# A change to a kernel

A Trainium2 kernel in Tile. Each change is traced through the code before it is run; then its result is given, and at the end why.

## The inputs

From the reference program:

~~~python
D_MODEL = 2048
BATCH = 1
SEQ = 512
DEPTH = 1
CTX_LEN = 256
GRID_W = 64
HEAD_DIM = 128
ATT_W = (3 * D_MODEL) // 4
N_Q_HEADS = ATT_W // HEAD_DIM
N_KV_HEADS = 4
Q_PER_KV = N_Q_HEADS // N_KV_HEADS
KV_W = N_KV_HEADS * HEAD_DIM
FNET_W = D_MODEL // 4
N_FNET_GROUPS = 4
FNET_GROUP = FNET_W // N_FNET_GROUPS
ROPE_THETA = 10000.0
ROPE_AXIS_DIM = HEAD_DIM // 2
ROPE_NFREQ = ROPE_AXIS_DIM // 2
Q_BLOCK = 128
EPS = 1e-6
OFF_Q = 0
OFF_K = OFF_Q + ATT_W
OFF_V = OFF_K + KV_W
OFF_ZA = OFF_V + KV_W
OFF_UB = OFF_ZA + ATT_W
OFF_ZB = OFF_UB + FNET_W
OFF_GA = OFF_ZB + FNET_W
OFF_GB = OFF_GA + D_MODEL
IN_W = OFF_GB + D_MODEL
R_ZA = 0
R_UB = OFF_UB - OFF_ZA
R_ZB = OFF_ZB - OFF_ZA
R_GA = OFF_GA - OFF_ZA
R_GB = OFF_GB - OFF_ZA
kernel_name = "hybrid_gqa_fnet_gated_dit_block"
_drawn_inputs = setup_inputs
def setup_inputs(seed: int = 0) -> dict:
    key = jax.random.key(seed)
    ks = jax.random.split(key, 16)
    f32 = jnp.float32
    nrm = lambda k, shape, s: jax.random.normal(k, shape, f32) * s
    return {
        "x": nrm(ks[0], (BATCH, SEQ, D_MODEL), 1.0),
        "c": nrm(ks[1], (BATCH, D_MODEL), 1.0),
        "ctx": nrm(ks[2], (BATCH, CTX_LEN, D_MODEL), 1.0),
        "c_ctx": nrm(ks[3], (D_MODEL,), 1.0),
        "w_ada": nrm(ks[4], (DEPTH, D_MODEL, 3 * D_MODEL), D_MODEL ** -0.5),
        "b_ada": nrm(ks[5], (DEPTH, 3 * D_MODEL), 0.01),
        "norm_g": 1.0 + nrm(ks[6], (DEPTH, D_MODEL), 0.01),
        "w_in": nrm(ks[7], (DEPTH, D_MODEL, IN_W), D_MODEL ** -0.5),
        "q_norm_g": 1.0 + nrm(ks[8], (DEPTH, HEAD_DIM), 0.01),
        "k_norm_g": 1.0 + nrm(ks[9], (DEPTH, HEAD_DIM), 0.01),
        "w_proj_a": nrm(ks[10], (DEPTH, ATT_W, D_MODEL), ATT_W ** -0.5),
        "w_proj_b": nrm(ks[11], (DEPTH, FNET_W, D_MODEL), FNET_W ** -0.5),
        "w_out": nrm(ks[12], (DEPTH, D_MODEL, D_MODEL), D_MODEL ** -0.5),
        "final_g": 1.0 + nrm(ks[13], (D_MODEL,), 0.01),
    }
def setup_inputs(seed=0):
    import zlib
    import numpy as np
    out = dict(_drawn_inputs(seed))
    spreads = {}
    factors = {'ctx': 5.043,
     'b_ada': 8.0,
     'norm_g': 8.0,
     'q_norm_g': 8.0,
     'k_norm_g': 8.0,
     'final_g': 5.567}
    for name, (base, spread) in spreads.items():
        noise = np.random.default_rng([zlib.crc32(name.encode()), seed]).standard_normal(out[name].shape)
        drawn = base * np.exp(spread * noise) if base else spread * noise
        out[name] = __import__('jax').numpy.asarray(drawn.astype(out[name].dtype))
    for name, factor in factors.items():
        out[name] = (out[name] * factor).astype(out[name].dtype)
    return out
~~~

## The kernel

This version passes the check below. Parts that the changes do not touch are left out, as marked.

~~~python
from contextlib import ExitStack, nullcontext
import numpy as np
import concourse.bass as bass
import concourse.tile as tile
from concourse import mybir
from concourse._compat import with_exitstack
from concourse.masks import make_identity
F32 = mybir.dt.float32
F32R = mybir.dt.float32r
ACT = mybir.ActivationFunctionType
ALU = mybir.AluOpType
AX = mybir.AxisListType
PSUM = bass.MemoryType.PSUM
DRAM = bass.MemoryType.DRAM
P = 128
D = 2048
T = 512
C = 256
KK = D // P
HD = 128
NH = 12
NKV = 4
GQ = NH // NKV
NKEY = T + C
KT = NKEY // P
EPS = 1e-6
GRID = 64
THETA = 10000.0
# ... lines 29 to 35 stand in the diff
         + [(10, 2, 0, 4), (10, 2, 4, 2), (12, 2, 0, 4), (10, 2, 6, 2), (14, 2, 0, 4)] + [(12, 4, t, 2) for t in (4, 6)])
TURNS = {0: (0, 4, 1, 5, 2, 6, 3, 7), RAWS - 1: (0, 4, 1, 5, 2, 3, 6, 7)}
RAW = 4
HL, MORE_HL = 3, 2
FORMS = ("Z5", "S2", "S3", "S4")
CHAIN = ((0, 0), (0, 1), (1, 1), (1, 0))
PRODUCTS = (("P1", "A11", 0, "a"), ("Q5", "Z5", 1, "b"), ("P2", "A12", ((1, 0),), "a"), ("Q6", "S2", 2, "b"),
            ("P7", "S3", ((0, 0),), "c"), ("Q3", "S4", ((1, 1),), "b"), ("Q4", "A22", 3, "c"))
ONE_GROUP = ("P1", "Q5", "P2", "Q6", "P7", "Q3", "Q4")
OUT_GROUP = ("P1", "P2", "Q5", "Q6", "P7", "Q3", "Q4")
# ... lines 46 to 71 left out
def between(g, name, pc):
    f, ready = {"P1": ("Z5", True), "Q5": ("S3", True), "P2": ("S2", pc > 1), "Q6": ("S4", False),
                "P7": ("S4", True)}.get(name, (None, True))
    return [(f, pc % 2, ready)] if f and g == 0 and (pc > 1 or name == "P2") else []
XCH = [(0, 2), (2, 2), (4, 3), (7, 3), (10, 3), (13, 3)]
def start_pieces():
    off, r = 0, []
    for p in STEPS:
        cols = p[1] * p[3] * P
        r.append((off, cols) + p)
# ... lines 82 to 84 left out
def block_kernel(ctx, tc, xT, ctx_rows, ctx_toks, x, c_row, w_ss, w_gate, vecs, qkg, rope, dft_c, dft_s,
# ... lines 86 to 88 left out
    def region(name, side="left", **kw):
        st = ExitStack()
        return st, st.enter_context(tc.tile_pool(name=name, bufs=1, side=side, **kw))
# ... lines 92 to 106 left out
    b_d = dsc.tile([2, P, 2, T], F32, name="b_d")
    g_d = dsc.tile([2, 2, 4, P, 1024], F32, name="g_d")
    yb_d = dsc.tile([2, 4, P, 1024], F32, name="yb_d")
    pss, ps = region("ps", None, space=PSUM)
# ... lines 111 to 115 left out
    def slot(pool, shape, dt=F32):
        n = turns[pool] = turns.get(pool, -1) + 1
# ... lines 118 to 126 left out
    def split_from(src, hi, lo):
        first = nc.scalar.activation(hi, src, ACT.Copy)
        return first, nc.vector.tensor_tensor(lo, src, hi.bitcast(F32), op=ALU.subtract)
    todo, ahead = [], []
    chain, left = [], [0] * 4
    raw_pools, hl_pools = [(wp, RAW, "raw", RAW)], [wp] * HL
    class Piece:
        def __init__(self, key, parts, cols, n, kind="wp", stage=None, pc=0, nxt=None, dst=None, off=False):
            self.key, self.parts, self.cols, self.n, self.kind = key, parts, cols, n, kind
            self.stage, self.pc, self.nxt, self.dst = stage, pc, nxt, dst
            self.raws, self.out, self.aside, self.off = [], None, False, off
    def stream(key, src, *a, **k):
        todo.append(Piece(key, src if isinstance(src, list) else [src], *a, **k))
    def start_load():
        e = todo[0]
        if callable(e):
            if e():
                todo.pop(0)
                return True
            return False
        used = [p for a in ahead for p, _ in a.raws]
        free = [p for p in raw_pools for _ in range(p[1] - used.count(p))]
        if len(e.parts) > len(free) or e.stage == 0 and (not chain or left[e.pc]):
            return False
        todo.pop(0)
        for p, src in zip(free, e.parts):
            raw = p[0].tile([P, 1024], F32, tag=p[2], bufs=p[3], name=uid("wr"))[:, : e.cols]
            asked[0] = asks[0].dma_start(raw if len(src.shape) == 2 else raw.rearrange("p (i j c) -> p i j c", i=4, j=2), src)
            e.raws.append((p, raw))
# ... lines 156 to 158 left out
        ahead.append(e)
        return True
    may, asks, asked = [0], [nc.sync], [None]
    def load_more():
        while todo and len(ahead) < 8 and may[0] and start_load():
# ... lines 164 to 171 left out
    def hl_tiles():
        hl_pools.append(hl_pools.pop(0))
# ... lines 174 to 181 left out
    def split_piece(e):
        if e.out is not None or e.kind == "raw":
            return
        raws = [r for _, r in e.raws]
        src = raws.pop(0) if e.stage is None else chain[e.pc]
        for r in raws:
            nc.vector.tensor_tensor(src, src, r, op=ALU.add)
        if e.off:
            with ExitStack() as line:
                if e.key[1] in DIFF_IN_LINE:
                    line.enter_context(tc.issue_after(split_of[-2][1].ins))
                nc.vector.tensor_tensor(src, chain[e.pc], src, op=ALU.subtract)
        hi, lo = e.dst() if e.dst else hl_tiles()
        if isinstance(hi, Halves):
            for k in range(2):
                last_split.append(split_from(src[:, 512 * k : 512 * k + 512].rearrange("p (a c) -> p a c", a=2),
                                             hi.parts[k], lo.parts[k]))
        else:
            hi, lo = hi[:, : e.cols], lo[:, : e.cols]
            with ExitStack() as line:
                if in_line:
                    for i in last_split[-1]:
                        line.enter_context(tc.issue_after(i.ins))
                last_split.append(split_from(src, hi, lo))
        split_of.append(last_split[-1])
        if e.nxt is not None:
            nc.gpsimd.dma_start(chain[e.pc], e.nxt, accum_op=ALU.add)
        if e.stage == 3:
            left[e.pc] = 0
        r = lambda t: t if isinstance(t, Halves) else t.rearrange("p (n m) -> p n m", n=e.n)
        e.out = (r(hi), r(lo))
    def get(key):
        load_more()
        turn = [e for e in ahead if not e.aside]
        assert turn[0].key == key, (turn[0].key, key)
        for e in turn[: min(look[0], len(hl_pools))]:
            if e is turn[0] or e.key[0] != "V":
                split_piece(e)
        load_more()
        e = turn[0]
        ahead.remove(e)
        free.extend(p[0::2] for p, _ in e.raws if p in retired)
        return e.raws[0][1] if e.kind == "raw" else e.out
    def get_aside(key):
        while not any(e.key == key for e in ahead):
            assert start_load(), key
        e = next(e for e in ahead if e.key == key)
        ahead.remove(e)
        free.extend(p[0::2] for p, _ in e.raws if p in retired)
        load_more()
        return e.raws[0][1]
# ... lines 233 to 235 left out
    def take(shape, dt=F32, pool=None):
        p = next((p for p in free if p[0] is pool), free[0])
# ... lines 238 to 241 left out
    def give(*ts):
        free.extend(home.pop(id(t))[0] for t in ts)
    def mm3(o, ah, al, bh, bl, start, stop, cont=False):
        nc.tensor.matmul(o, ah, bh, start=start, stop=False, skip_group_check=cont)
        nc.tensor.matmul(o, ah, bl, start=False, stop=False, skip_group_check=cont)
        nc.tensor.matmul(o, al, bh, start=False, stop=stop, skip_group_check=cont)
# ... lines 248 to 256 left out
    nc.sync.dma_start(small, vecs)
    cvt, bada, ng = small[:, : 2 * KK], small[:, 2 * KK : 5 * KK], small[:, 5 * KK :]
    bsc1 = const.tile([P, KK], F32, name="bsc1")
    nc.vector.tensor_scalar(bsc1, bada[:, KK : 2 * KK], 1.0, None, op0=ALU.add)
    shift = const.tile([P, KK, 2], F32, name="shift")
    gain = const.tile([P, KK, 2], F32, name="gain")
    gcol = const.tile([P, KK], F32, name="gcol")
    gparts = const.tile([P, 2 * KK], F32, name="gparts")
    pairs = []
# ... lines 266 to 275 stand in the diff
        new = [take((1024,), F32R) for _ in range(2)]
        kept.setdefault(key, []).extend(new)
        return new
    class BranchWeights:
        def __init__(self, n):
            self.chunks = A_CHUNKS[n]
        def __getitem__(self, i):
            return w_pab[self.chunks[i[1]], 3 * i[0] + i[2]]
    def stream_product(name, g, w, by_dve, pieces=4):
        what = next(p[2] for p in PRODUCTS if p[0] == name)
        for pc in range(pieces):
            key = (name, g, pc)
            part = lambda i: w[CHAIN[i][0], CHAIN[i][1], pc]
            r = (pc + CHAIN_FROM.get(g, 0)) % 4
            if isinstance(what, tuple) and name == "P7" and g >= BRANCH_A:
                stream(key, [p7_d[g - BRANCH_A, pc]], 1024, 2, pc=r)
            elif isinstance(what, tuple):
                off = name == "P7"
                stream(key, [w[a, b, pc] for a, b in what], 1024, 2, pc=r, nxt=part(3) if off else None, off=off)
            else:
                stream(key, [part(what)] if what in by_dve else [], 1024, 2, stage=what, pc=r,
# ... lines 297 to 299 left out
    def stream_keys(g):
        stream(("K", g), flat(k_d[g]), NKEY, KT, "raw")
        stream(("V", g), flat(v_d[g]), NKEY, KT, dst=lambda: tiles(g))
# ... lines 303 to 306 left out
    for g in range(LAST + 1):
        for name in ONE_GROUP:
            if (g, name) == (LAST, "Q4"):
                stream_keys(0)
            if g == KV:
                f = CTX_FORMS.index(next(f for n, f, _, _ in PRODUCTS if n == name))
                stream(("cf", name), cf_d[:, :, f].rearrange("i p j c -> p i j c"), 1024, 8, dst=ctx_tiles)
            stream_product(name, g, w_g[g], BY_DVE_GATES)
            for pc in range(4):
                p = context_piece(g, name, pc)
                if p:
                    src, cols = (ctx_toks[p[1]], 1024) if p[0] == "cn" else (ctx_rows[p[1]], 4 * C)
                    stream(p, src, cols, 1, "raw")
                    todo.insert(len(todo) - 4 + pc, todo.pop())
            for pc in range(4):
                if (g, name, pc) in GATE_AT:
                    q = GATE_AT[g, name, pc]
                    stream(("gate", q), w_gate[q], 1024, 1, "raw")
                    e = todo.pop()
                    at = next(i for i, x in enumerate(todo) if x.key == (name, g, pc))
                    todo.insert(at + 1, e)
    for i in range(2):
        stream(("b", i), flat(b_d[i]), 1024, 2, dst=lambda: tiles("b"))
    q = NGATE
    for n, j in enumerate(CHUNKS):
        for pc in BRANCH_B:
            stream(("pab", j, pc), w_pab[j, pc], 1024, 2)
        for keys in (False, True):
            while q < 2 * KK and (GATE_STEPS[q - NGATE] < 12 * n + 9 or keys and n + 1 == NKV):
                stream(("gate", q), w_gate[q], 1024, 1, "raw")
# ... lines 337 to 339 left out
                stream_keys(n + 1)
    for n in range(2):
        for name in BRANCH_GROUP:
            stream_product(name, BRANCH_A + n, BranchWeights(n), (), 3)
    for name in OUT_GROUP:
        stream_product(name, 8, w_o[1], BY_DVE_OUT)
    for name in ONE_GROUP:
        stream_product(name, 9, w_o[0], BY_DVE_OUT)
    pst, ppool = region("part", "right")
# ... lines 349 to 355 stand in the diff
        with ExitStack() as line:
            if last_load[0] is not None and q is nc.sync:
                line.enter_context(tc.issue_after(last_load[0]))
            ins = q.dma_start(*a).ins
        if q is nc.sync:
            last_load[0] = ins
    def load_x(n):
        a, n = XCH[n]
        ask(nc.sync, xt[:, a : a + n, :], xT[:, a : a + n, :])
    def load_start():
# ... lines 366 to 369 left out
        last_load[0] = asked[0].ins
    def wada_load(kb):
        r = []
        for h in range(2):
            r.append(pap.tile([P, 8, 256], F32, tag="wada", bufs=4, name=uid("wa")))
# ... lines 375 to 378 left out
    for _ in range(2):
# ... lines 380 to 382 left out
    load_x(1)
    c2 = pap.tile([P, KK, 32], F32, name="c2")
    nc.vector.memset(c2, 0.0)
    rt = pap.tile([P, 1], F32, name="rt")
    ce = pap.tile([P, 2 * KK], F32, name="ce")
    with tc.issue_after(nc.scalar.activation(ce, cvt, ACT.Exp, scale=-1.0).ins):
        nc.scalar.activation(rt, ones[:, 0:1], ACT.Sqrt)
    nc.vector.tensor_scalar(ce, ce, 1.0, None, op0=ALU.add)
    nc.vector.reciprocal(ce, ce)
# ... lines 392 to 404 stand in the diff
    sq = [hm_tile([P, 2, T], F32, name=uid("sq")) for _ in range(KK // 2)]
    total = sq[0][:, 0, :]
    def squares(a, n):
        for q in range(a, a + n):
            v = sq[q // 2][:, q % 2, :]
            nc.scalar.activation(v, xt[:, q, :], ACT.Square)
            if q:
                nc.vector.tensor_tensor(total, total, v, op=ALU.add)
    two = [ps.tile([P, 512], F32, tag="b2", bufs=2, name=uid("pd")) for _ in range(2)]
    wacc = two[1][:, 256:]
    def warm(n):
        for _ in range(n):
            nc.tensor.matmul(wacc, ones, pick[:, 0:2, :].rearrange("p t c -> p (t c)"), start=True, stop=True)
    def matvec(kb, h):
        acc, w = two[kb % 2][:, :256], wada[kb][h]
        for k in range(8):
            j, n = k % 4, 8 * h + k
            nc.tensor.matmul(acc[32 * j : 32 * j + 32], c2[:, n, :], w[:, k, :], start=n < 4, stop=n >= KK - 4)
    o_of, sp_of = {}, {}
    def modulate(kb):
        for h in range(2):
            matvec(kb, h)
        o = o_of[kb] = pap.tile([P, 256], F32, tag="ada_o", bufs=2, name=uid("ado"))
        wada.pop(kb)
        return nc.scalar.copy(o, two[kb % 2][:, :256])
# ... lines 430 to 432 left out
    def columns(kb):
        sp = two[kb % 2][:, 256:]
        turned(sp, o_of.pop(kb))
        r = pap.tile([P, 2, 2], F32, tag="ada_r", bufs=2, name=uid("adr"))
        nc.vector.tensor_reduce(r, sp.rearrange("p (h g r) -> p h r g", h=2, g=4)[:, :, 0:2, :], axis=AX.X, op=ALU.add)
        nc.vector.tensor_scalar(gain[:, kb, :], r[:, 1, :], bsc1[:, kb : kb + 1], ng[:, kb : kb + 1],
                                op0=ALU.add, op1=ALU.mult)
        last = nc.vector.tensor_scalar(shift[:, kb, :], r[:, 0, :], bada[:, kb : kb + 1], None, op0=ALU.add)
        if kb < RAWS:
            nc.scalar.copy(sf[:, kb, 0:1], shift[:, kb, 0:1])
        return last
    start_raw = {}
    def shift_sums(kb):
        w, cacc = [t[:, i : i + 256] for t, n in start_raw.pop(kb) for i in range(0, n, 256)], two[kb % 2][:, 256:]
        for j in range(4):
            nc.tensor.matmul(cacc[32 * j : 32 * j + 32], sf[:, kb, :], w[j], start=True, stop=True)
        if kb == 0:
            nc.scalar.copy(csum, cacc)
        else:
            nc.vector.tensor_tensor(csum, cacc, csum, op=ALU.add)
    def shift_columns():
        sp = two[(RAWS - 1) % 2][:, 256:]
        turned(sp, csum)
        nc.scalar.copy(corr.rearrange("p (j i) -> p i j", j=4), sp.rearrange("p (i j r) -> p i j r", i=2, j=4)[:, :, :, 0])
    norm_acc = []
    def norm_sum():
        acc = bank3()
        norm_acc.append(acc)
        nc.tensor.matmul(acc, ones, total, start=True, stop=True)
        for t in range(4):
            k = slice(32 * t, 32 * t + 32)
            nc.scalar.activation(root[k], acc[k, t * P : t * P + P], ACT.Sqrt, bias=eps_t[k, 0:1], scale=1.0 / D)
        nc.vector.reciprocal(root, root)
    def norm_spread():
        acc = norm_acc[0]
        for t in range(4):
            nc.tensor.matmul(acc[:, t * P : t * P + P], pick[:, t, :], root, start=True, stop=True)
        return nc.scalar.copy(rx, acc)
    def rows_of(kb):
        if kb % 2 == 0:
            pairs.append([hm_tile([P, 2, T], F32R, name=uid(n)) for n in ("hh", "hl")])
# ... lines 474 to 479 left out
    def make_h(kb):
        if kb >= RAWS and hhi[kb] is None:
            rows_of(kb)
        v = xt[:, kb, :]
        nc.vector.scalar_tensor_tensor(v, v, gain[:, kb, 0:1], rx, op0=ALU.mult, op1=ALU.mult)
        act = nc.scalar.activation(hhi[kb], v, ACT.Identity, bias=shift[:, kb, 0:1])
        return nc.vector.scalar_tensor_tensor(hlo[kb], v, shift[:, kb, 0:1], hhi[kb].bitcast(F32),
                                              op0=ALU.add, op1=ALU.subtract), act
    def form_row(j):
        a, b = xt[:, j, :], xt[:, j + 8, :]
        h, i = divmod(j, 4)
        d = pap.tile([P, 1], F32, tag="d", bufs=2, name=uid("d"))
# ... lines 492 to 503 stand in the diff
        sums_u = [bank() for _ in range(4)]
        for p in start_pieces():
            kb, nk, t, nt = p[2:]
            if (kb, t) == (KK - 4, 4):
                yield 0
            raw = ahead[0].raws
            wh, wl = get(("start", p))
            if kb < RAWS:
                start_raw.setdefault(kb, []).append((raw[0][1], nt * P))
# ... lines 513 to 515 left out
            elif nt == 8:
                order = [order[i] for i in TURNS.get(kb, TURNS[0])]
            for tile in order:
                for i, k in tile:
                    whole_sum = t + i < 4
                    if not whole_sum and k == 0:
                        acc = bank3()
                    elif whole_sum:
                        acc = sums_u[t + i]
                    c = slice(P * i, P * i + P)
                    mm3(acc, wh[:, k, c], wl[:, k, c], hhi[kb + k], hlo[kb + k],
                        k == 0 and (not whole_sum or kb in (0, RAWS)), k == nk - 1, cont=whole_sum and kb not in (0, RAWS))
                if k == nk - 1 and (not whole_sum or kb + nk in (RAWS, KK)):
                    keep(t + i, acc, kb, nk)
                yield 3
    work = start_work()
    def some(n):
        for _ in range(n):
            next(work)
    def behind(ins):
        line = ExitStack()
# ... lines 537 to 544 stand in the diff
            load_more()
        may[0] = 0
    with tc.manual_schedule(engines={mybir.EngineType.PE}):
        warm(7)
        ins = modulate(0)
        with behind((ins, columns(0))):
            split_next()
        warm(5)
        ins = make_raw(0)
        with behind(ins):
            for _ in range(2):
                split_next()
            squares(*XCH[0])
        for kb in range(RAWS):
            if kb + 2 == RAWS:
                load_x(RAWS)
# ... lines 561 to 566 stand in the diff
            shift_sums(kb)
            copied = modulate(kb + 1)
            some(1 if kb == 0 else 2)
            with behind((copied, columns(kb + 1))):
                if kb:
                    split_next()
            if kb + 1 < RAWS:
# ... lines 574 to 591 stand in the diff
        ins = make_h(RAWS)
# ... lines 593 to 598 stand in the diff
        some(2)
        with behind((columns(6),)):
            spread_rows(6, 7)
        some(1)
        modulate(7)
# ... lines 604 to 615 stand in the diff
                    split_next()
                if kb == 6:
                    spread_rows(0, 1, 2, 3)
                for k in (kb, kb + 1):
                    if k >= 8:
                        form_row(k - 8)
                    if k - 6 < RAWS:
                        make_h(k - 6)
                if kb == KK - 2:
                    split_next()
                    split_next()
            ask_more(ins[1], 8)
            for k in (kb + 2, kb + 3):
                if k < KK:
                    wada[k] = wada_load(k)
            if kb == 6:
                some(8)
                for k in (8, 9):
                    modulate(k)
                    some(1)
                    columns(k)
# ... lines 637 to 642 stand in the diff
                modulate(kb + 3)
                some(1 if kb == 8 else 2)
                columns(kb + 2)
# ... lines 646 to 678 stand in the diff
    def channels(g):
        ah = fnp.tile([P, 4, 256], F32R, tag="ah", bufs=2, name=uid("ah"))
        al = fnp.tile([P, 4, 256], F32R, tag="al", bufs=2, name=uid("al"))
        for m2 in range(2):
            acc = bank()
            for i in range(2):
                mt = 2 * m2 + i
                s = slice(mt * P, (mt + 1) * P)
                mm3(acc[:, 256 * i : 256 * i + 256], uh[:, g, s], ul[:, g, s], fch[:, 0, :], fch[:, 1, :], True, True)
            split_from(acc.rearrange("p (i n) -> p i n", i=2), ah[:, 2 * m2 : 2 * m2 + 2, :], al[:, 2 * m2 : 2 * m2 + 2, :])
        AH[g] = ah, al
    def positions(g):
        ah, al = AH.pop(g)
        acc = bank()
        for e in range(2):
            o = acc[:, 256 * e : 256 * e + 256]
            n = slice(256 * e, 256 * e + 256)
# ... lines 696 to 702 stand in the diff
                                       alt(part[:, 4 + g, :]), op0=ALU.mult, op1=ALU.mult)
    def gate_b(g):
        z = part[:, 4 + g, :]
        e = fnp.tile([P, T], F32, tag="sil", bufs=1, name=uid("e"))
        nc.scalar.activation(e, z, ACT.Sigmoid)
        nc.vector.tensor_tensor(z, z, e, op=ALU.mult)
    channels(0)
    channels(1)
    for g in range(4):
# ... lines 712 to 715 left out
    ordered.close()
    fn.close()
    for i in range(2):
        nc.gpsimd.dma_start(b_d[i], part[:, 4 + 2 * i : 6 + 2 * i, :])
    pst.close()
    pss.close()
# ... lines 722 to 724 left out
    evs, evp = region("evp", "right", reuse_waits="tile")
    new_ev = lambda: evp.tile([P, 2, 512], F32, tag="ev", bufs=4, name=uid("ev"))
    qzs, qzp = region("qzp", "right", reuse_waits="tile")
    pgs, psp = region("psp", None, space=PSUM, reuse_waits="tile")
# ... lines 729 to 731 left out
    def make_form(f, h):
        whole[f, h] = src = whole.pop(("S3" if f == "S2" else "S2", h))
# ... lines 734 to 742 left out
    def split_form(src):
        pair_of = []
        for _ in range(2):
            i = turn_fm[0] % KK if turn_fm[0] < KK else (2, 3, 0, 1)[turn_fm[0] % 4]
            turn_fm[0] += 1
            pair_of.append(slot_tile((fms[i], f"s{i}"), (4, 256), F32R))
        hi, lo = pair_of
        split_from(src, hi, lo)
# ... lines 751 to 766 left out
    def after(n, f):
        later.append((tick[0] + n, f))
    def job():
        tick[0] += 1
        due = next((x for x in later if x[0] <= tick[0]), None)
# ... lines 772 to 774 left out
        elif jobs:
            jobs.pop(0)()
    class Banks:
        def __init__(self):
            self.b = [pair("x") for _ in range(2)]
        def __getitem__(self, i):
            return self.b[i[1]][i[0], 0, i[2]]
    class Group:
        def __init__(self, g, forms, new, done, tags, last=None, pieces=4):
            self.g, self.forms, self.new, self.done, self.tags, self.last = g, forms, new, done, tags, last
            self.acc, self.V, self.more, self.pieces = {}, None, None, pieces
        def mm(self, a, form, j, t, w, start, stop, cont=False):
            s = slice(t * P, (t + 1) * P)
            ah, al = self.forms[form][j]
            mm3(a[:, t, :], ah[:, s], al[:, s], w[0][:, j % 2, :], w[1][:, j % 2, :],
                start, stop, cont)
        def run(self, name):
            for _ in self.steps(name):
                pass
        def steps(self, name):
            form, which = next((f, c) for n, f, _, c in PRODUCTS if n == name)
            if name == "Q3" and self.g >= BRANCH_A:
                which = "d"
            start = which not in self.acc
            if start:
                self.acc[which] = Banks() if self.last and which == "c" else pair(self.tags[which])
            a = self.acc[which]
# ... lines 802 to 806 left out
            for pc in range(self.pieces):
                w = get((name, self.g, pc))
# ... lines 809 to 823 left out
                if p:
                    (context_squares if p[0] == "cn" else context_row)(p[1], get(p))
                q = None if self.last else GATE_AT.get((self.g, name, pc))
                if q is not None:
                    use_gate(q, get(("gate", q)), last_split[-1][1])
# ... lines 829 to 839 left out
            elif name == "Q6":
# ... lines 841 to 843 left out
                if self.g >= BRANCH_A:
                    sub(self.X, self.V, self.acc["c"])
# ... lines 846 to 871 left out
        def finish(self, a, form):
            w = []
            for t in range(2):
                for j in range(8):
                    if len(w) <= j // 2:
                        w.append(get(("Q4", self.g, j // 2)))
# ... lines 878 to 881 left out
    def gate_done(half, c, v, t):
        t = new_ev() if t is None else t
# ... lines 884 to 938 left out
    class Context:
        def __init__(self):
            self.acc, self.e = pair("y"), flat(new_ev())
# ... lines 942 to 944 left out
        def begin(self, name):
            self.f = get(("cf", name))
            if name == "Q5":
                nc.sync.dma_start(self.K.rearrange("p (h d) -> p h d", h=4), qkg[:, 2:3, :].broadcast_to([P, 4, HD]))
        def products(self, name, which, pc, w, start):
            a = self.acc[:, 1 if which == "b" else 0, :]
            for k in range(2):
                j = 2 * pc + k
                fh, fl = (f.parts[j // 4][:, j % 4 // 2, P * (j % 2) : P * (j % 2) + P] for f in self.f)
                mm3(a, fh, fl, w[0][:, k, :], w[1][:, k, :], start and pc == 0 and k == 0, pc == 3 and k == 1,
                    cont=not start)
        def end(self, name, which):
            a = self.acc[:, 1 if which == "b" else 0, :]
# ... lines 958 to 990 left out
    def context_squares(i, raw):
        nc.scalar.activation(raw, raw, ACT.Square, accum_out=sums[:, i : i + 1])
    def context_norm():
# ... lines 994 to 996 left out
        with tc.issue_after(last_split[-1][1].ins):
            for b in range(2):
                nc.vector.tensor_scalar(diag[:, b, :], ident, ss[:, b : b + 1], None, op0=ALU.mult)
    def context_spread():
        acc = pair("y")[:, 0, :C]
        for b in range(2):
            nc.tensor.matmul(acc[:, b * P : b * P + P], ones, diag[:, b, :], start=True, stop=True)
        nc.scalar.copy(crs, acc)
    def context_row(i, raw):
        t, raw, line = cparts, raw.rearrange("p (b s c) -> p b s c", b=4, s=2), last_split[-1][1].ins
        a11, a21, a12, a22, s3, s2, s4 = (t[:, f] for f in range(7))
        for j in range(2):
            for q in range(2):
                kb = 2 * i + j + 8 * q
                with tc.issue_after(line):
                    nc.vector.scalar_tensor_tensor(t[:, 2 * q : 2 * q + 2, j, :], raw[:, 2 * q + j], gain[:, kb, 1:2],
# ... lines 1013 to 1033 left out
    def use_gate(q, w, line):
        with tc.issue_after(line.ins):
# ... lines 1036 to 1045 left out
    def get_keys(g):
        raw = get(("K", g))
        tk = next_wide() if g else flat(pair("x"))
        for t in range(KT):
            nc.tensor.transpose(tk[:, t * P : (t + 1) * P], raw[:, t * P : (t + 1) * P], ident)
        keys = tiles(g)
        split_from(tk[:, :NKEY], *(w[:, :NKEY] for w in keys))
        kv[g] = tuple(keys) + get(("V", g))
    def turn_queries(h, tq):
        for t in range(4):
            nc.tensor.transpose(tq[:, t * P : (t + 1) * P], qz[h][:, 0, t, :], ident)
        qs[h] = take((2, T), F32R)
        split_from(tq, qs[h][:, 0, :], qs[h][:, 1, :])
    load_rotations(qkg[:, 0:2, :])
    for g, kind in enumerate(KINDS):
        if g == 3:
            jobs += [lambda: None] * 12 + [context_norm, lambda: None, lambda: None, context_spread]
        elif g == KV:
            while jobs:
                job()
            assert not any(p[2] == "raw1" for e in ahead for p, _ in e.raws)
        elif g == KV + 1:
            qzs.close()
            gvs, gvp = region("gvp", "right", reuse_waits="tile")
            hl_pools += range(MORE_HL)
        group = Group(g, forms, new_ev, {"qz": qz_done, "kv": kv_done, "gate": gate_done}[kind], {"a": "x", "b": "y", "c": "x"})
        if g == KV:
            group.more = Context()
        for name in ONE_GROUP:
            if (g, name) in ((0, "Q4"), (KV + 1, "P1")):
                assert not any(p[2] == "raw0" for e in ahead for p, _ in e.raws)
# ... lines 1077 to 1079 left out
            if (g, name) == (0, "P7"):
                raw_pools.remove((rp, 1, "raw0", 1))
            if (g, name) == (0, "Q5"):
                hl_pools += range(MORE_HL)
            elif (g, name) == (0, "P2"):
                with tc.issue_after(last_split[-1][1].ins):
# ... lines 1086 to 1088 left out
            elif (g, name) == (KV, "Q5"):
                with tc.issue_after(last_split[-1][1].ins):
                    rotations(1.0)
            elif (g, name) == (KV - 1, "Q3"):
                raw_pools.remove((rp, 1, "raw1", 1))
                hl_pools[:] = [p for p in hl_pools if not isinstance(p, int)]
            elif (g, name) == (KV + 1, "Q6"):
                raw_pools += [(rp, 1, "raw1", 1), (gvp, 2, "raw", 2)]
            elif (g, name) == (LAST, "P7"):
                raw_pools.remove((gvp, 2, "raw", 2))
# ... lines 1099 to 1102 left out
            elif (g, name) == (LAST, "Q4"):
                hl_pools[:] = [p for p in hl_pools if not isinstance(p, int)]
                get_keys(0)
                jobs.append(lambda: turn_queries(0, pair("y")[:, 0, :]))
            group.run(name)
    gvs.close()
    evs.close()
    free += [(hm, f"s{(9 + i) % KK}") for i in range(KK)]
    ats_, atp = region("atp", "right", reuse_waits="tile")
    pgs.close()
# ... lines 1113 to 1118 left out
    assert not any(p[0] is gvp for e in ahead for p, _ in e.raws)
    todo_gb, gb = [(j, h) for j in CHUNKS for h in range(2)], {}
    left[:] = [1] * 4
    def load_gb():
        if todo_gb:
            j, h = todo_gb.pop(0)
# ... lines 1125 to 1127 left out
    def filler():
        bsl = []
        for i in range(2):
            hi, lo = get(("b", i))
            bsl += [(hi[:, n, :], lo[:, n, :]) for n in range(2)]
        load_gb()
        for j in CHUNKS:
            w = [get(("pab", j, pc)) for pc in BRANCH_B]
            for t in range(4):
# ... lines 1137 to 1139 left out
                acc = fill_acc
                s = slice(t * P, t * P + P)
                for k in range(4):
                    hi, lo = bsl[k]
                    mm3(acc, hi[:, s], lo[:, s], w[k // 2][0][:, k % 2, :], w[k // 2][1][:, k % 2, :], k == 0, k == 3)
                    if k < 3:
                        yield
                nc.vector.tensor_tensor(y[:, t % 2, :], acc, y[:, t % 2, :], op=ALU.mult)
# ... lines 1148 to 1155 left out
        give(*kept.pop("b"))
    fl = filler()
    def fill(n):
        for _ in range(n):
            next(fl, None)
# ... lines 1161 to 1165 left out
    def scores(i):
# ... lines 1167 to 1171 left out
        m = 512 if sc is not wide[1] else 256
        for a, b in ((0, m), (m, NKEY)):
            mm3(sc[:, a:b], qh, ql, kh[:, a:b], kl[:, a:b], True, True)
# ... lines 1175 to 1178 left out
        if t == 3:
            give(qs.pop(h))
# ... lines 1181 to 1186 left out
    def turn(i):
        p = probs.pop(i)
# ... lines 1189 to 1194 left out
        split_from(tp[:, :NKEY].rearrange("p (k q) -> p k q", k=KT), *(w[:, :, c] for w in pts[i // 2]))
        give(p)
    def values(half):
        h, second = divmod(half, 2)
        vh, vl = kv[h // GQ][2:]
        pth, ptl = pts.pop(half)
        av = b1()
        for k in range(KT):
            mm3(av[:, :256], vh[:, k, :], vl[:, k, :], pth[:, k, :], ptl[:, k, :], k == 0, k == KT - 1)
        for t in range(2):
            nc.tensor.transpose(av[:, 256 + t * P : 256 + (t + 1) * P], qz[h][:, 1, 2 * second + t, :], ident)
        if second:
            give(qz.pop(h))
            if h % GQ == GQ - 1:
                give(*kept.pop(h // GQ))
        pc, k = divmod(h, 2)
        if k == 0 and not second:
            AT[pc] = take((2, T))
# ... lines 1213 to 1216 left out
        if pc < 3:
            if not second:
# ... lines 1219 to 1221 left out
                split_from(at, A1[pc][:, 0, k, :], A1[pc][:, 1, k, :])
# ... lines 1223 to 1227 left out
        if pc not in A2 and (second or h == NH - 1):
            A2[pc] = [take((2, T), F32R) for _ in range(2)]
            bheld["A12", pc - 3] = A2[pc]
        if h == NH - 1:
            split_from(at, *(w[:, k, c] for w in A2[pc]))
        elif second:
            split_from(AT[pc][:, k, :], *(w[:, k, :] for w in A2[pc]))
# ... lines 1235 to 1240 left out
    def branch_form(name, q, src):
        t = take((2, 2, 256), F32R)
        bheld[name, q] = [t]
        split_from(src, t[:, 0], t[:, 1])
# ... lines 1245 to 1262 left out
    ga, merged, raws = {}, {}, {}
# ... lines 1264 to 1268 left out
    def branch_done(n, half, c, v, t):
        j = A_CHUNKS[n][c]
        t = take((2, 512)) if t is None else t
        w = ga.pop((half, j))
# ... lines 1273 to 1287 left out
    def turn_merged(j, half):
        m, tp = merged.pop((j, half)), pair(6)
# ... lines 1290 to 1294 left out
        raws.setdefault(j, [None, None])[half] = r = take((4, 256))
        nc.scalar.copy(r.rearrange("p (b k) c -> p b (k c)", b=2), tp)
    def weight_sum(n):
# ... lines 1298 to 1301 left out
        summed.append((t, lambda: nc.gpsimd.dma_start(t, part(2), accum_op=ALU.add),
                       lambda: nc.gpsimd.dma_start(p7_d[i, pc], t)))
    summed = []
    more_raw = [(p, 1, t, 1) for p, t in (free.pop(), free.pop())]
    raw_pools += more_raw
# ... lines 1307 to 1309 left out
    for i in range(NSTEP + 3):
# ... lines 1311 to 1331 left out
        if 13 <= i < 31:
# ... lines 1333 to 1337 left out
            if step == 2:
                give(summed.pop()[0])
        if i == 3:
            with tc.issue_after(maxima[0].ins), tc.issue_after(maxima[1].ins):
# ... lines 1342 to 1344 left out
        if i == 33:
            for p in more_raw:
                raw_pools.remove(p)
                retired.append(p)
                if not any(r is p for a in ahead for r, _ in a.raws):
                    free.append(p[0::2])
        if i in GATE_STEPS:
            n = NGATE + GATE_STEPS.index(i)
            use_gate(n, get_aside(("gate", n)), maxima[0])
            if n == 2 * KK - 1:
                raw_pools.append((rp, 1, "raw0", 1))
        for q, name in {43: [(0, "Z5"), (0, "S3")], 44: [(0, "S2")], 45: [(0, "S4")], 47: [(1, "Z5")], 48: [(1, "S3")],
                        49: [(1, "S2"), (1, "S4")]}.get(i, ()):
            branch_forms(q, name)
        if i == NSTEP - 1:
            a_groups.append(a_group(0))
            first = a_groups[0].steps("P1")
        if NSTEP > i - 2 >= NSTEP - 3:
            next(first)
            next(first)
    ats_.close()
# ... lines 1366 to 1372 left out
    def form(name, h):
        (a11, a21), (a12, a22) = raws[h], raws.get(h + 2, (None, None))
# ... lines 1375 to 1390 left out
        split_from(src, hi, lo)
# ... lines 1392 to 1403 left out
    for _ in first:
        pass
    a_groups.append(a_group(1))
    for n, group in enumerate(a_groups):
        for name in BRANCH_GROUP[1 - n :]:
# ... lines 1409 to 1428 left out
            if n:
                for f in A_FORM[name]:
                    for q in range(3):
                        give(*bheld.pop((f, q), ()))
# ... lines 1433 to 1440 left out
    def finish_chunk(half, j):
        t = o[half, j]
        with tc.issue_after(last_split[-1][0].ins), tc.issue_after(last_split[-1][1].ins):
# ... lines 1444 to 1451 left out
    def out_done(half, j, v, t):
        if (half, j) == (0, 1):
# ... lines 1454 to 1457 left out
            with tc.manual_schedule(engines={mybir.EngineType.DVE, mybir.EngineType.Activation}):
# ... lines 1459 to 1463 left out
                r[0].root()
# ... lines 1465 to 1470 left out
                r[1].root()
# ... lines 1472 to 1479 left out
        t = new_o() if t is None else t
# ... lines 1481 to 1486 left out
    class Rms:
# ... lines 1488 to 1496 left out
        def scale_part(self, j, parts):
            v, r = o[self.t // 2, j][:, self.t % 2, :], self.r[:, 1:2]
            for c, _ in parts:
                nc.scalar.mul(v[:, c], v[:, c], r)
                nc.sync.dma_start(out[self.t * P : (self.t + 1) * P, 512 * j + c.start : 512 * j + c.stop], v[:, c])
        def root(self):
# ... lines 1503 to 1514 left out
    def last(Y, a, t):
# ... lines 1516 to 1520 left out
        with tc.manual_schedule(engines={mybir.EngineType.DVE, mybir.EngineType.Activation}):
# ... lines 1522 to 1528 left out
            else:
                r.add()
                r.root()
# ... lines 1532 to 1539 left out
    def free_form(name):
        for h in range(2):
            give(*held.pop((name, h)))
    last_y[:] = [1, 1]
    more = (free.pop(0), free.pop(0))
    hl_pools.append(more)
# ... lines 1546 to 1549 left out
    for name in ONE_GROUP:
# ... lines 1551 to 1555 left out
        if name in ("P7", "Q3"):
            in_line.append(True)
            hl_pools.insert(0, (free.pop(0), free.pop(0)))
            look[0] += 1
        last_group.run(name)
        free_form(next(f for n, f, _, _ in PRODUCTS if n == name))
# ... lines 1562 to 1565 left out
def _constants():
    pos = np.arange(T)
# ... lines 1568 to 1572 left out
    cos = np.stack([cos, cos], axis=2).reshape(T, HD)
    sin = np.stack([-sin, sin], axis=2).reshape(T, HD)
# ... lines 1575 to 1577 left out
    f = np.concatenate([np.arange(0, T, 2), np.arange(1, T, 2)])
    a = 2 * np.pi * (np.outer(np.arange(T // 2), f) % T) / T
    dft_s = np.stack([np.cos(a), np.sin(a)]).reshape(2, 2, P, T).transpose(2, 0, 1, 3).reshape(P, 2, 2 * T).astype(np.float32)
    return np.ascontiguousarray(rope), np.ascontiguousarray(dft_c), np.ascontiguousarray(dft_s)
def _layout(x, c, ctx, c_ctx, w_ada, b_ada, norm_g, w_in, q_norm_g, k_norm_g, w_proj_a, w_proj_b, w_out, final_g):
# ... lines 1583 to 1585 left out
    col = lambda v: np.asarray(v).reshape(KK, P).T
    rope, dft_c, dft_s = _constants()
    d = {}
    d["xT"] = A(x.T.reshape(KK, P, T).transpose(1, 0, 2))
    d["ctx_rows"] = A(ctx.T.reshape(2, 4, 2, P, C).transpose(1, 3, 0, 2, 4).reshape(4, P, 4 * C))
# ... lines 1591 to 1602 left out
    d["rope"], d["dft_c"], d["dft_s"] = rope, dft_c, dft_s
    w3 = w_in.reshape(KK, P, IN_W)
    cols = lambda kb, nk, o, n: w3[kb : kb + nk, :, o : o + n].transpose(1, 0, 2)
    d["w_start"] = A(np.concatenate(
        [np.concatenate([cols(kb, nk, o, P) for o in START[t : t + nt]], axis=2).reshape(-1)
         for _, _, kb, nk, t, nt in start_pieces()]))
# ... lines 1609 to 1619 left out
def kernel(**inputs):
# ... lines 1621 to 1624 left out
    aps = {k: nc.dram_tensor(f"in_{k}", v.shape, mybir.dt.from_np(v.dtype), kind="ExternalInput").ap()
           for k, v in arrays.items()}
    out = nc.dram_tensor("out_y", (T, D), F32, kind="ExternalOutput").ap()
# ... lines 1628 to 1630 left out
    return r.results[0]["out_y"].reshape(1, T, D)
~~~

## The check

Each version is built for the chip and then run in the instruction-level simulator with its race detector on. The run must end, and the outputs must be finite and agree with the reference within bounds. A version can fail by a data race, a semaphore race, a deadlock, NaN or inf, wrong values, a read of memory that it has not written, or a refusal by the build. The simulator fills memory that was never written with NaN and refuses most reads of bytes that still belong to an earlier tile. Tile gives a tile its slot at its first write; tiles of one tag take their slots in the order in which the code first writes them, while other ready work may be reordered; a deadlock over slots is found when the kernel is built. The race detector takes semaphore waits and drains, with what follows from them, as order. Queue order serves between TensorE's matmuls and transposes, except in the row-tile case below; on another engine it does not order a compute instruction's write after an earlier compute instruction's read, whatever the distance. It also counts as data races, when nothing orders them, two engines on one PSUM bank and 32-partition quadrant, reads included; two matmuls from different row tiles of one tiling mode into one bank and quadrant; and two Pool instructions in which different Q7 cores both read or both write the same 16 partitions, the cores being counted from each operand's start partition. A wait on an engine's compute instruction covers its earlier compute instructions. Most reads of SBUF or PSUM bytes last written under another tensor's name are refused, padding included.

## Change 1, to the kernel above

~~~diff
--- before.py
+++ after.py
@@ -29,7 +29,6 @@
 O_Q, O_K, O_V, O_ZA, O_UB, O_ZB, O_GA, O_GB, IN_W = 0, 1536, 2048, 2560, 4096, 4608, 5120, 7168, 9216
 START = [O_UB + P * i for i in range(4)] + [O_ZB + P * i for i in range(4)]
 NS = len(START)
-MORE_RAW = 8
 RAWS = 5
 STEPS = ([(0, 1, 0, 2), (0, 1, 2, 6)] + [(k, 1, 0, 8) for k in range(1, 6)]
          + [(k, 2, t, 4) for k in range(6, 10, 2) for t in (0, 4)]
@@ -266,10 +265,11 @@
     hhi = [None] * KK
     hlo = [None] * KK
     for p in start_pieces():
-        if p[2:5:2] == (KK - 4, 4):
-            for q in range(2):
-                stream(("dfts", q), dft_s[:, q], 1024, 2, "raw")
+        if p[2:5:2] == (KK - 4, 0):
+            stream(("dfts", 0), dft_s[:, 0], 1024, 2, "raw")
             stream(("dftc", 0), dft_c, 256, 1, "raw")
+        elif p[2:5:2] == (KK - 4, 4):
+            stream(("dfts", 1), dft_s[:, 1], 1024, 2, "raw")
         stream(("start", p), w_start[p[0] : p[0] + P * p[1]].rearrange("(p c) -> p c", p=P), p[1], p[2 + 1])
     kept = {}
     def tiles(key):
@@ -349,7 +349,6 @@
     part = ppool.tile([P, NS, T], F32, name="part")
     pt = lambda i: part[:, i, :]
     pa, pap = region("pa", "right")
-    mr, mrp = region("mr")
     xt = pap.tile([P, KK, T], F32, name="xt")
     last_load = [None]
     def ask(q, *a):
@@ -392,13 +391,14 @@
     nc.vector.tensor_tensor(c2[:, :, 0:2].rearrange("p k j -> p j k"),
                             cvt.rearrange("p (j k) -> p j k", j=2),
                             ce.rearrange("p (j k) -> p j k", j=2), op=ALU.mult)
-    csum = pap.tile([P, 256], F32, name="csum")
     sf = pap.tile([P, RAWS, 32], F32, name="sf")
     nc.vector.memset(sf, 0.0)
     corr = ppool.tile([P, NS], F32, name="corr")
+    fch = ppool.tile([P, 2, 256], F32R, name="fch")
+    fsq = [ppool.tile([P, 2, 2, T], F32R, name="fsq0")]
     rx = pap.tile([P, T], F32, name="rx")
     t = hm_tile([P, 2, T], F32, name=uid("nm"))
-    pick, root = t[:, 0, :].rearrange("p (t c) -> p t c", t=4), t[:, 1, :P]
+    pick, root, csum = t[:, 0, :].rearrange("p (t c) -> p t c", t=4), t[:, 1, :P], t[:, 1, 256:]
     nc.gpsimd.memset(pick, 0.0)
     for t in range(4):
         nc.gpsimd.memset(pick[32 * t : 32 * t + 1, t, :], 1.0)
@@ -492,12 +492,13 @@
         nc.vector.tensor_tensor(d, shift[:, j, 0:1], shift[:, j + 8, 0:1], op=ALU.subtract)
         nc.vector.tensor_tensor(whole["S3", h][:, i, :], a[:, :256], a[:, 256:], op=ALU.subtract)
         nc.vector.scalar_tensor_tensor(whole["Z5", h][:, i, :], a[:, 256:], d, b[:, 256:], op0=ALU.add, op1=ALU.subtract)
+    finals = []
     def keep(t, acc, kb, nk):
         dst = pt(t)
         if kb == 0 or t < 4 and kb < RAWS:
             nc.scalar.copy(dst, acc)
         elif kb + nk == KK:
-            nc.vector.scalar_tensor_tensor(dst, acc, corr[:, t : t + 1], dst, op0=ALU.add, op1=ALU.add)
+            finals.append(nc.vector.scalar_tensor_tensor(dst, acc, corr[:, t : t + 1], dst, op0=ALU.add, op1=ALU.add))
         else:
             nc.vector.tensor_tensor(dst, acc, dst, op=ALU.add)
     def start_work():
@@ -537,8 +538,13 @@
         for i in ins:
             line.enter_context(tc.issue_after(i.ins))
         return line
+    def split_table(q):
+        split_from(get(("dfts", q)).rearrange("p (m n) -> p m n", m=2), fsq[q][:, 0], fsq[q][:, 1])
     def split_next():
-        split_piece(next(e for e in ahead if e.out is None and e.kind != "raw"))
+        e = next(e for e in ahead if e.out is None and e.kind != "raw")
+        split_piece(e)
+        if e.key[1][2] >= RAWS:
+            e.raws = []
     def ask_more(act, n):
         may[0] = n
         with tc.issue_after(act.ins):
@@ -561,6 +567,9 @@
             wada[kb + 2] = wada_load(kb + 2)
             if kb + 2 < RAWS:
                 load_x(kb + 2)
+            if kb + 2 == RAWS:
+                with behind(ins):
+                    squares(*XCH[RAWS])
             some(5 if kb == 0 else 2)
             if kb == RAWS - 1:
                 norm_sum()
@@ -574,18 +583,16 @@
                 ins = make_raw(kb + 1)
                 some(2 if kb == 0 else 4)
                 with behind(ins):
-                    squares(*XCH[kb + 1])
-                    if kb + 2 == RAWS:
-                        squares(*XCH[RAWS])
+                    for i in ((1, 2), (3,), (4,), ())[kb]:
+                        squares(*XCH[i])
             else:
                 some(1)
-                act = norm_spread()
+                norm_spread()
                 some(3)
-            if kb + 2 <= RAWS:
+            for _ in range(1 if kb + 2 <= RAWS else 2):
                 load_start()
         shift_columns()
         asks[0] = nc.scalar
-        ask_more(act, 2)
         def spread_rows(*ts):
             for t in ts:
                 nc.vector.tensor_tensor(pt(t), pt(t), rx, op=ALU.mult)
@@ -593,6 +600,7 @@
         with behind(ins):
             spread_rows(4, 5)
             split_next()
+        ask_more(ins[1], 2)
         wada[7] = wada_load(7)
         some(2)
         modulate(6)
@@ -604,12 +612,9 @@
         some(1)
         columns(7)
         some(2)
-        ask_more(ins[1], 2)
         for kb in range(6, KK, 2):
             ins = make_h(kb), make_h(kb + 1)
             ins = ins[0] + ins[1]
-            if kb == MORE_RAW:
-                raw_pools.insert(0, (mrp, 2, "raw", 2))
             with behind(ins):
                 if kb < KK - 2:
                     split_next()
@@ -637,6 +642,19 @@
                     some(1)
             elif kb == KK - 2:
                 some(8)
+            elif kb == 10:
+                some(4)
+                modulate(12)
+                some(2)
+                columns(12)
+                some(2)
+                modulate(13)
+                some(1)
+                columns(13)
+                some(1)
+                with behind(ins):
+                    split_table(0)
+                    split_from(get(("dftc", 0)), fch[:, 0, :], fch[:, 1, :])
             else:
                 some(8 if kb == 8 else 4)
                 modulate(kb + 2)
@@ -646,33 +664,31 @@
                 columns(kb + 3)
                 some(3 if kb == 8 else 4)
             ask_more(ins[1], 8)
-    raw_pools.pop(0)
     may[0], asks[0], look[0] = 1 << 30, nc.sync, 4
     while next(work):
         pass
     pa.close()
-    mr.close()
     rp = ctx.enter_context(tc.tile_pool(name="rp", bufs=1, reuse_waits="tile"))
     chain += [rp.tile([P, 1024], F32, name=f"R{pc}") for pc in range(4)]
     raw_pools += [(rp, 1, f"raw{i}", 1) for i in range(2)]
     fn, fnp = region("fn")
     uh = fnp.tile([P, 4, T], F32R, name="uh")
     ul = fnp.tile([P, 4, T], F32R, name="ul")
-    fch = fnp.tile([P, 2, 256], F32R, name="fch")
-    fsq = fnp.tile([P, 2, 2, 2, T], F32R, name="fsq")
+    fsq.append(fnp.tile([P, 2, 2, T], F32R, name="fsq1"))
+    split_table(1)
     def halves(g):
         u2 = fnp.tile([P, T], F32, tag="u2", bufs=2, name=uid("u2"))
         nc.vector.tensor_tensor(u2[:, :256], part[:, g, :256], part[:, g, 256:], op=ALU.add)
         nc.vector.tensor_tensor(u2[:, 256:], part[:, g, :256], part[:, g, 256:], op=ALU.subtract)
         split_from(u2, uh[:, g, :], ul[:, g, :])
-    for q in range(2):
-        split_from(get(("dfts", q)).rearrange("p (m n) -> p m n", m=2), fsq[:, 0, q], fsq[:, 1, q])
-    raw = get(("dftc", 0))
-    split_from(raw, fch[:, 0, :], fch[:, 1, :])
-    for g in range(4):
-        halves(g)
     ordered = ExitStack()
     ordered.enter_context(tc.manual_schedule(engines={mybir.EngineType.PE}))
+    for n in range(4):
+        next(work)
+        if n < 2:
+            with behind((finals[-1],)):
+                halves(2 * n)
+                halves(2 * n + 1)
     for _ in work:
         pass
     AH = {}
@@ -696,7 +712,7 @@
             for a in range(2):
                 c = slice(128 * a, 128 * a + 128)
                 for r in range(2):
-                    mm3(o, ah[:, 2 * e + r, c], al[:, 2 * e + r, c], fsq[:, 0, a, r, n], fsq[:, 1, a, r, n],
+                    mm3(o, ah[:, 2 * e + r, c], al[:, 2 * e + r, c], fsq[a][:, 0, r, n], fsq[a][:, 1, r, n],
                         a == 0 and r == 0, a == 1 and r == 1)
         alt = lambda v: v.rearrange("p (s e) -> p e s", e=2)
         nc.vector.scalar_tensor_tensor(alt(part[:, 4 + g, :]), acc.rearrange("p (e s) -> p e s", e=2), 1.0 / 256.0,
~~~

### Trace

1. Hunks in order.
- `MORE_RAW` goes.
- Stream order: `dfts 0` and `dftc` now come before piece (12,t=0), and `dfts 1` before (12,t=4).
- Pool `mr` (2 x 4 KiB) goes.
- `csum` becomes a view of the `nm` tile. `fch` (2 KiB) and `fsq0` (8 KiB) move to `ppool`.
- `keep` records `finals`.
- New `split_table`. `split_next` clears `e.raws` for kb >= 5.
- The squares of the x chunks move earlier.
- Two `load_start` calls at kb=4, and `ask_more(ins[1], 2)` moves.
- A special kb=10 branch, which splits the tables.
- The `mr` pops and close go.
- `fsq1` stays in `fn`, and `halves` are interleaved with the last four tiles.
- `positions` indexes `fsq[a]`.

2. Does `get(("dfts", 0))` meet its assertion? Piece order at the tail is (10,0), (10,4), dfts0, dftc, (12,0), (10,6), (14,0), dfts1, (12,4), (12,6). The lines that build `order` are left out, so yields are counted from `some`. The RAWS loop gives 5+1+2=8 at kb=0, 2+2+4=8 at kb=1 to 3 and 2+2+1+3=8 at kb=4, so 40. Row 5 takes 2+2+1+1+2=8. kb=6 takes 8+4=12, kb=8 takes 8+1+3=12, and old kb=10 takes 4+2+4=10. kb=12 takes 10 and kb=14 takes 8.

3. Twelve yields for a pair of rows fits 8 single-row tiles for the whole sums plus 4 two-row tiles for the rest. On that count (10,0) has 8 and (10,4) has 2, exactly 10. The new branch has 4+2+2+1+1=10. Both pieces have been taken and dfts0 leads `ahead` when `split_table(0)` runs. kb=12 then covers (12,0) and (10,6), kb=14 covers (14,0), and the next value is `yield 0`. The assertion holds.

4. Are the pieces in `ahead` when `split_next` or `get` wants them, with only four raw slots? The splits run a, b, 1 at the start, then 2, 3, 4, 5 at kb=1 to 4. After `make_h(5)` comes (6,0). kb=6 takes (6,4) and (8,0). kb=8 takes (8,4) and (10,0), kb=10 (10,4) and (12,0), kb=12 (10,6) and (14,0), kb=14 (12,4) and (12,6).

5. Loads, with unsplit raws counted. The number of initial loads is left out; three or four both serve. With four, kb=4 ends with 5 (cleared), (6,0), (6,4), (8,0). Splitting (6,0) and asking for 2 brings (8,4) and (10,0), so four are used. kb=6 splits two and loads (10,4) and dfts0. kb=8 splits two and loads dftc and (12,0). kb=10 splits two and loads (10,6) and (14,0), making `ahead` seven long, below 8. Both tables are then taken, and the closing `ask_more` loads dfts1 and (12,4). kb=12 loads (12,6). Everything wanted at kb=14 is present.

6. Could a cleared `raws` overwrite data still in use? From row 5 on, the raw tile is read only by `split_piece`; `start_raw` keeps `if kb < RAWS` tiles, and those are not cleared. The new DMA is another tile of the tag, so it waits for the release of the old one. Does the load of (14,0) need the slot of dfts0, still unread? Slots are taken from those free, and the splits of (10,4) and (12,0) freed two. Those splits hang on `make_h`, not on this load. No cycle.

7. hi/lo ring of three: at kb=14, (14,0) is live while (12,4) and (12,6) take the slots of (12,0) and (10,6), whose matmuls are already in the code. Later `get` of dfts1 looks at dfts1, (12,4), (12,6), all raw or already split. `get` of (12,4) and `get` of (12,6) may split P1 pieces 0 and 1 into the slots of (14,0) and (12,4), each consumed by then.

8. `e.key[1][2]`: the key is `("start", p)` with p=(off, cols, kb, nk, t, nt), so index 2 is kb. No P1 piece can be in `ahead` then, as `e.stage == 0 and (not chain` refuses it.

9. `csum = t[:, 1, 256:]` is 256 wide. `root` is columns 0 to 127 and `pick` is row 0, so they are disjoint. First write is `nc.scalar.copy(csum, cacc)` at kb=0, in full. Is the slot reused too early? `free += [(hm, f"s{(9 + i) % KK}")...` tells of 9+16 tiles over 16 tags. `nm` is the first, eight `sq` follow, and rows 0 to 5 make 15. The 17th tile belongs to rows 6 and 7, made after `shift_columns()`. The view is safe, and `t` is rebound only afterwards.

10. Squares: start (0); kb=0 chunks 1, 2; kb=1 chunk 3; kb=2 chunk 4; top of kb=3 chunk 5. Loads: chunk 1 beforehand, chunks 2 to 5 at the tops of kb=0 to 3. Each square follows its load in the code, q rises in order and all 16 rows are added once before `norm_sum`. `ins` at the top of kb=3 is that of `make_raw(3)`.

11. kb=10 order: `modulate(12)` uses `two[0]`, its `columns` the other half of the same bank; `modulate(13)` uses `two[1]`. The start flag of a matmul clears bits over the bank and not data (the Trainium skill, PSUM page), and `columns(12)` is emitted before any later matvec in `two[0]`. `wada` 12 and 13 are loaded just above. Gains and shifts of 12 and 13 exist before `make_h(12)`.

12. Shapes: `fsq[q][:, 0]` is [P,2,512] against 1024 columns split m=2. Old `fsq[:, 0, a, r, n]` equals new `fsq[a][:, 0, r, n]`. `fch` halves are 256 wide. All of it is SBUF, ACT and DVE. `fsq1` is written before `positions`.

13. Tail: after `yield 0`, (12,4) and (12,6) have two tiles each by the count of step 3, so four `next(work)` calls succeed. Are rows 0 to 3 final at the first `halves`? (14,t=0) has kb+nk=16, so `keep` made those finals at kb=14. `finals[-1]` is a DVE instruction and exists.

14. Space in the `pa` phase: +10240 - 8192 - 1024 = +1024 bytes. Later 10 KiB only moves from `fn` to `part`. The total cannot be formed from the printed lines.

15. Weighing: no fault found. The riskiest new access is the early reuse of raw slots with dfts0 waiting; `e.raws = []` after `split_piece(e)` and the slot release close it. What remains is 1 KiB of SBUF and the unseen `order` lines. The forecast is a pass.

Verdict before the run: it passes the check (chance of passing: 82 in 100).

### Result

The version passed the check.

## Why change 1 passed

A near version read memory that it had not written, or went out of bounds:

~~~text
RuntimeError: Attempt to read data for sbuf tensor xt_111 (id: 21) accessed memory that's uninitialized
~~~

From that version to this one:

~~~diff
--- before.py
+++ after.py
@@ -568,4 +568,7 @@
             if kb + 2 < RAWS:
                 load_x(kb + 2)
+            if kb + 2 == RAWS:
+                with behind(ins):
+                    squares(*XCH[RAWS])
             some(5 if kb == 0 else 2)
             if kb == RAWS - 1:
@@ -581,5 +584,5 @@
                 some(2 if kb == 0 else 4)
                 with behind(ins):
-                    for i in ((1, 2), (3,), (4, 5), ())[kb]:
+                    for i in ((1, 2), (3,), (4,), ())[kb]:
                         squares(*XCH[i])
             else:
~~~

The place that could most easily break is the order of `squares` and `load_x` on `xt`. Chunk 5, `(13, 3)`, is rows 13 to 15, and its only load is `load_x(RAWS)` under `if kb + 2 == RAWS`, at the top of the trip kb=3.

The near version had `((1, 2), (3,), (4, 5), ())[kb]`. At kb=2 it therefore emitted the squares of rows 13 to 15 one trip before the code wrote them. Its message names that read: tensor `xt_111`, memory "uninitialized". The message gives no rows, but rows 13 to 15 are the only ones whose code order differs between the versions.

This version keeps `(4,)` at kb=2, where `load_x(4)` stands at the top of the same trip. It puts `squares(*XCH[RAWS])` at kb=3, after `load_x(RAWS)`, in its own `if kb + 2 == RAWS:` block.

The deciding rule comes from the code and the stated check: dependencies follow the written order, so a read written before its first write has no producer to wait for, and unwritten memory counts as a fault. `norm_sum()` comes at kb=4, after all 16 rows have been added to `total`.

The early raw-slot reuse also holds: `e.raws = []` comes after `split_piece(e)`, and rows below `RAWS` keep their raws for `start_raw`.

On a chip. No chip run of this version is shown, and a pass in the simulator leaves that open.

The trace in hindsight. Step 10 decided it: it lists each chunk's load and square per trip and puts chunk 5 at the top of kb=3, which is exactly what the near version got wrong. Step 9's 15 tiles, step 14's 1024 bytes, and the yield counts 40, 8, 12, 12, 10, 10, 8 all recount. Step 15 ranked the raw slots as the riskiest place, while the near run shows the `xt` order was one as well. Steps 3 and 13 rest on the left-out `order` lines, step 5 on the left-out initial loads, and step 14 on an unformed total. The pass settles for the simulator that the assertions in `get` hold, that space suffices and that no slot cycle arises.

To carry over. When a change moves reads of a chunked tile to earlier trips of a software pipeline, list for each trip which chunk's load has already been written in the code, and check every moved read against that list, the last chunk above all if its load sits under a condition of its own.
